# Two-layer sequence model: bidirectional state-space scan, convolution, pooling and MLP

A Trainium2 kernel in Tile, and a series of changes to it. Each change is traced through the code, then its result is given.

Layer 0 projects the normalised inputs into the PSUM banks `ux` and `uc`, evacuates them to `Z` and transposes them into `U`, whose partitions are (in-chunk time, channel) for 32 groups. Eight stages of four groups follow: `step_params` builds `GT`, `Er`, `Ei`, `Rt`, `Or`, `Oi` and `Kt` two stages ahead, and `step_main` forms chunk states on the PE, scans them on the Vector engine and writes `ysb`. `y_out` turns four stages of `ysb` into `nh` and `nl`, while `fill` slips the `vgt`, `conv` and `ada_rest` work between stages. Matrix products with split operands use a high and a low part in three matmuls. Tracked reads and writes, together with slot waits per tag (PSUM tags "s" 4, "c" 2, "m" 1, "n" 1), order all of it.

## The inputs

The reference program's inputs, by name, type and shape:

~~~text
x: float32 [1, 512, 1024]
c: float32 [1, 1024]
ctx: float32 [1, 256, 1024]
c_ctx: float32 [1024]
w_ada: float32 [2, 1024, 6144]
b_ada: float32 [2, 6144]
norm_mix_g: float32 [2, 1024]
norm_mlp_g: float32 [2, 1024]
w_in: float32 [1, 1024, 1536]
w_out: float32 [1, 1024, 1024]
s5_lam_re: float32 [1, 2, 32, 64]
s5_lam_im: float32 [1, 2, 32, 64]
s5_log_step: float32 [1, 2, 32]
s5_b_re: float32 [1, 2, 32, 64, 16]
s5_b_im: float32 [1, 2, 32, 64, 16]
s5_c_re: float32 [1, 2, 32, 16, 64]
s5_c_im: float32 [1, 2, 32, 16, 64]
s5_d: float32 [1, 512]
s5_w_glu: float32 [1, 512, 512]
conv_w: float32 [1, 31, 512]
conv_b: float32 [1, 512]
conv_ln_g: float32 [1, 512]
conv_ln_b: float32 [1, 512]
pool_w: float32 [1, 4, 256, 256]
pool_b: float32 [1, 4, 256]
pool_scale: float32 [1, 1024]
mlp_w1: float32 [2, 1024, 4096]
mlp_w2: float32 [2, 4096, 1024]
final_g: float32 [1024]
~~~

## The kernel

This version passes the check below. Parts that the changes do not touch are left out, as marked.

~~~python
import math
import numpy as np
import concourse.bass as bass
import concourse.tile as tile
from concourse import mybir
F32 = mybir.dt.float32
F32R = mybir.dt.float32r
I32 = mybir.dt.int32
AF = mybir.ActivationFunctionType
OP = mybir.AluOpType
PSUM = bass.MemoryType.PSUM
DRAM = bass.MemoryType.DRAM
D = 1024
L = 512
LC = 256
KT = 8
NG = 32
PH = 16
T = 8
NCH = L // T
NCC = LC // T
NJ = NCH + NCC
FF = 4096
EPS = 1e-6
CONVK = 31
WINS = (2, 4, 8, 16)
NLEV = 8
GQ = 4
NST = NG // GQ
VP = L + 31
X4 = L + 28
SLOT = 544
RING0 = (3, 2, 2)
RING1 = (4, 3, 3)
NTMP = 6
FILL = ("v0", "c0", "v1 v2", "c1 v3", "a2", "c2 a2", "a2", "a3 c3 a3", "")
NREST = (1, 1, 1, 1, 2, 2, 2, 2)
NB = 16
LB = 5
CORD = ((), (), (0,), (1,), (2, 3), (4, 5), (6,), (7,))
SLOTS = dict(e=7, g=4, cv=3)
HALF = (slice(0, L // 2), slice(L // 2, L))
POOLSRC = (slice(0, 264), slice(264, L))
# ... lines 44 to 49 left out
GELU_C = 2.0 * math.sqrt(2.0 / math.pi)
SM = {}
# ... lines 52 to 56 left out
SMW = _o
def body(tc, I, out, dbg=None):
    nc = tc.nc
    V, S, G, PE = nc.vector, nc.scalar, nc.gpsimd, nc.tensor
    dma = nc.sync.dma_start
    def tt(e, o, a, b, op):
        e.tensor_tensor(o, a, b, op=op)
    def mul(e, o, a, b):
        e.tensor_tensor(o, a, b, op=OP.mult)
    def add(e, o, a, b):
        e.tensor_tensor(o, a, b, op=OP.add)
    def sub(e, o, a, b):
        e.tensor_tensor(o, a, b, op=OP.subtract)
    def ts(o, a, s1, op0, s2=None, op1=None):
        if s2 is None:
            V.tensor_scalar(o, a, s1, None, op0=op0)
        else:
            V.tensor_scalar(o, a, s1, s2, op0=op0, op1=op1)
    def stt(o, a, s, b, op0, op1):
        V.scalar_tensor_tensor(o, a, s, b, op0=op0, op1=op1)
    def f(ap):
        return ap.bitcast(F32)
    def copy(e, o, a):
        if e is S:
            S.activation(o, a, AF.Copy)
        else:
            e.tensor_copy(o, a)
    def split(o_h, o_l, src, eh, el):
        copy(eh, o_h, src)
        sub(el, o_l, src, f(o_h))
    def mm3(ps, wh, wl, xh, xl, first, last):
        PE.matmul(ps, wh, xh, start=first, stop=False)
        PE.matmul(ps, wh, xl, start=False, stop=False)
        PE.matmul(ps, wl, xh, start=False, stop=last)
    with tc.tile_pool(name="persist", bufs=1) as P, tc.tile_pool(name="ps", bufs=1, space=PSUM) as PS:
        nh = P.tile([128, KT, L], F32R, name="nh")
        nl = P.tile([128, KT, L], F32R, name="nl")
        sm = P.tile([128, SMW], F32, name="sm")
        ident = P.tile([128, 128], F32, name="ident")
        ones = P.tile([128, 128], F32, name="ones")
        mod = P.tile([128, 2, 6, KT], F32, name="mod")
        def smv(n):
            o, w = SM[n]
            return sm[:, o:o + w]
# ... lines 101 to 103 left out
        def rsqrt_small(ps_ap, m, n, scale):
            x = P.tile([128, 4], F32, name="rs_x", tag="rs_x", bufs=2)[:m, :n]
            yi = P.tile([128, 4], I32, name="rs_y", tag="rs_y", bufs=2)[:m, :n]
            t = P.tile([128, 4], F32, name="rs_t", tag="rs_t", bufs=2)[:m, :n]
            y = f(yi)
            ts(x, ps_ap, scale, OP.mult, EPS, OP.add)
            ts(yi, x.bitcast(I32), -0.5, OP.mult, 1597463007.0, OP.add)
            for _ in range(3):
                mul(V, t, y, y)
                stt(t, x, -0.5, t, OP.mult, OP.mult)
                stt(y, t, 1.5, y, OP.add, OP.mult)
            return y
        def blocks(ntok):
            nj = -(-ntok // 128)
            while ntok % nj:
                nj += 1
            return nj, ntok // nj
# ... lines 121 to 134 left out
        def bank(nm, tag):
            return PS.tile([128, 512], F32, name=nm, tag=tag, bufs=dict(s=4, c=2, m=1, n=1)[tag])
        def tmp(nm, n=512, dt=F32):
            return P.tile([128, 512], dt, name=nm, tag="t", bufs=NTMP)[:, :n]
        def htile(nm, shape):
            return P.tile(shape, F32, name=nm, tag="H", bufs=1)
# ... lines 141 to 145 left out
        class Ring:
            def __init__(self, pool, bufs):
                self.pool, self.bufs = pool, bufs
            def raw(self, src, shape):
                w = self.pool.tile([128] + list(shape), F32, name="wraw", tag="wraw", bufs=self.bufs[0])
                dma(w, src)
                return w
            def get(self, src, shape, eh=S, el=V):
                w = self.raw(src, shape)
                wh = self.pool.tile([128] + list(shape), F32R, name="whi", tag="whi", bufs=self.bufs[1])
                wl = self.pool.tile([128] + list(shape), F32R, name="wlo", tag="wlo", bufs=self.bufs[2])
                split(wh, wl, w, eh, el)
                return wh, wl
        posr = smv("posr").rearrange("p (d r) -> p d r", d=4)
        posc = smv("posc").rearrange("p (d r) -> p d r", d=4)
        def load_x(t):
            for d0 in range(0, KT, 2):
                dma(t[:, d0:d0 + 2], I["xT"][:, d0:d0 + 2])
        def add_pos(e, t, d):
            hv = t[:, d].rearrange("p (r c) -> p r c", r=8)
            pe = posr[:, d, :, None] if d < 4 else posc[:, d - 4, None, :]
            add(e, hv, hv, pe.to_broadcast([128, 8, 64]))
        def sumsq(h, tk):
            n = tk.stop - tk.start
            acc = tmp("acc", n)
            for d in range(KT):
                if d == 0:
                    S.activation(acc, h[:, d, tk], AF.Square)
                else:
                    q = tmp("sq", n)
                    S.activation(q, h[:, d, tk], AF.Square)
                    add(V, acc, acc, q)
            return acc
        def norm_mod(h, tk, a, b):
            acc = sumsq(h, tk)
            n = tk.stop - tk.start
            R = bcast_rsqrt([acc], n, D)
            for d in range(KT):
                t = tmp("tn", n)
                mul(V, t, h[:, d, tk], R)
                yield d, t, a(d), b(d)
        def mlp_norm(h, l, tk):
            for d, t, a, b in norm_mod(h, tk, lambda d: mod[:, l, 4, d:d + 1], lambda d: mod[:, l, 3, d:d + 1]):
                S.activation(t, t, AF.Identity, bias=b, scale=a)
                split(nh[:, d, tk], nl[:, d, tk], t, V, G)
        def mixer0(P0):
            ring = Ring(P0, RING0)
            PG = P0.tile([128, 2, NG, T], F32, name="PG")
            PO = P0.tile([128, 2, NG, T], F32, name="PO")
            ph = P0.tile([128, 2, NLEV, NG], F32, name="ph")
            R8 = P0.tile([128, NG], F32, name="R8")
            EB = P0.tile([128, 2, NG, NB], F32, name="EB")
            Bb = P0.tile([128, 2, NG, PH], F32, name="Bb")
            Cc = P0.tile([128, 2, NG, PH], F32, name="Cc")
            dsk = P0.tile([PH, NG], F32, name="dsk")
            S2 = P0.tile([128, KT, 32], F32, name="S2")
            sel = P0.tile([128, 32], F32, name="sel")
            def w4(nm, tag, dt=F32, n=512):
                w = SLOT if tag == "cv" else 512
                return P0.tile([128, w], dt, name=nm, tag=tag, bufs=SLOTS[tag])[:, :n]
            lre = P0.tile([128, NG], F32, name="lre")
            lim = P0.tile([128, NG], F32, name="lim")
            lst = P0.tile([128, NG], F32, name="lst")
# ... lines 209 to 212 left out
            ctx = P0.tile([128, KT, LC], F32, name="ctx", tag="A")
            G.memset(S2, 0.0)
            cs = P0.tile([128, 2, KT], F32, name="cs")
# ... lines 216 to 219 left out
            def ada_half(src):
                r = []
                for i in range(2):
                    w = w4("wah", "g")
                    dma(w.rearrange("p (k m) -> p k m", m=128), src[:, 4 * i:4 * i + 4])
                    r += [w[:, k * 128:k * 128 + 128] for k in range(4)]
                return r
            def ada_full(src):
                w = ring.raw(src, [KT, 128])
                return [w[:, k] for k in range(KT)]
            def ada_pe(srcs, ld, tag="n"):
                n = len(srcs)
                ws = [l(src) for l, src in zip(ld, srcs)]
                def go():
                    ps = bank("ps_ada", tag)
                    for i, w in enumerate(ws):
                        for kt in (0, 2, 4, 6, 1, 3, 5, 7):
                            j = kt // 2
                            PE.matmul(ps[32 * j:32 * j + 32, i * 128:i * 128 + 128], S2[:, kt, :], w[kt],
                                      start=kt % 2 == 0, stop=kt % 2 == 1, tile_position=(0, 32 * j))
                    a = P0.tile([128, 256], F32, name="ada", tag="ada", bufs=1)[:, :n * 128]
                    copy(S, a, ps[:, 0:n * 128])
                    p2 = ps[:, 256:256 + 2 * n]
                    for i in range(n):
                        PE.matmul(p2[:, 2 * i:2 * i + 2], a[:, i * 128:i * 128 + 128], sel[:, 0:2], start=True, stop=True)
                    return p2.rearrange("p (m v) -> p m v", v=2)
                return go
            scr = P0.tile([128, NG * 128], F32, name="scr", tag="U")
            used = [0]
            def small(n=NG, dt=F32):
                r = scr[:, used[0]:used[0] + n]
                used[0] += n
                return r.bitcast(dt) if dt is not F32 else r
            sx = P0.tile([128, 2, L], F32, name="sx", tag="ysb")
            Rs = [small(L), small(LC)]
            def norm_x():
                for d in range(KT):
                    add_pos(EPOS[d], x0, d)
                    if d < 2:
                        S.activation(sx[:, d], x0[:, d], AF.Square)
                    else:
                        q = w4("sq", "cv")
                        S.activation(q, x0[:, d], AF.Square)
                        add(V, sx[:, d % 2], sx[:, d % 2], q)
                copy(S, Rs[0], bcast_rsqrt([sx[:, 0], sx[:, 1]], L, D))
            def norm_c():
                qs = []
                for d in range(0, KT, 2):
                    q = w4("sq", "cv")
                    S.activation(q.rearrange("p (a b) -> p a b", a=2), ctx[:, d:d + 2], AF.Square)
                    if qs:
                        add(G, qs[0], qs[0], q)
                    qs.append(q)
                copy(S, Rs[1], bcast_rsqrt([qs[0][:, 0:LC], qs[0][:, LC:2 * LC]], LC, D))
            Br_, Bi_ = (P0.tile([128, NG * PH], F32, name="Bx", tag="K2", bufs=2) for _ in range(2))
            ux = [bank("ux", "s") for _ in range(4)]
            uc = [bank("uc", "c") for _ in range(2)]
            ab = P0.tile([128, KT, 2, 2], F32, name="ab")
            adas, wus = {}, {}
# ... lines 279 to 291 left out
            def u_ada(d):
                p2 = adas[d]()
                bd = bada[:, 0].rearrange("p (m d) -> p m d", d=KT)[:, 0:2, d, None].to_broadcast([128, 2, 2])
                add(V, ab[:, d], p2, bd)
                ts(ab[:, d, 1], ab[:, d, 1], 1.0, OP.add, gv[:, 0, d:d + 1], OP.mult)
            whl = {}
            def u_mod(src, R, n, d, v, oh, ol):
                t = tmp("tn", n)
                mul(V, t, src, R)
                t2 = tmp("tm", n)
                S.activation(t2.rearrange("p (k c) -> p k c", k=T), t.rearrange("p (c k) -> p k c", k=T),
                             AF.Identity, bias=ab[:, d, 0, v:v + 1], scale=ab[:, d, 1, v:v + 1])
                split(oh, ol, t2, V, G)
            def u_mm(xh, xl, d, dst):
                wh, wl = whl[d]
                for i, ps in enumerate(dst):
                    ks = slice(128 * i, 128 * i + 128)
                    PE.matmul(ps, xh[:, ks], wh, start=d == 0, stop=False)
                    PE.matmul(ps, xh[:, ks], wl, start=False, stop=False)
                    PE.matmul(ps, xl[:, ks], wh, start=False, stop=d == KT - 1)
            def w_step(d):
                whl[d] = w4("wuh", "e", F32R), w4("wul", "e", F32R)
                split(*whl[d], wus[d], S, V)
            def x_step(d):
                u_mod(x0[:, d], Rs[0], L, d, 0, nh[:, d], nl[:, d])
                u_mm(nh[:, d], nl[:, d], d, ux)
            def c_step(d):
                c2 = w4("c2", "cv", F32R)
                ch, cl = c2[:, 0:LC], c2[:, LC:2 * LC]
                u_mod(ctx[:, d], Rs[1], LC, d, 1, ch, cl)
                u_mm(ch, cl, d, uc)
            def expm(x, n, e_out, em_out):
# ... lines 324 to 333 left out
                s = f(ki)
                if e_out is not None:
                    stt(e_out, p, 1.0, s, OP.add, OP.mult)
                if em_out is not None:
                    ts(em_out, s, -1.0, OP.add)
                    mul(V, p, p, s)
                    add(V, em_out, em_out, p)
            def cmul(e, orr, oi, ar, ai, br, bi, t):
                mul(e[0], orr, ar, br)
                mul(e[1], t, ai, bi)
                sub(e[2], orr, orr, t)
                mul(e[3], oi, ar, bi)
                mul(e[4], t, ai, br)
                add(e[5], oi, oi, t)
            dt_, a2, ea, em = small(), small(2 * NG), small(2 * NG), small(2 * NG)
            PW = small(2 * (T + 1) * NG).rearrange("p (r k q) -> p r k q", r=2, q=NG)
            def discretise():
                ts(lre, lre, -1e-4, OP.min)
                expm(lst, NG, dt_, None)
                mul(V, a2[:, 0:NG], lre, dt_)
                ts(a2[:, NG:2 * NG], a2[:, 0:NG], float(T), OP.mult)
                expm(a2, 2 * NG, ea, em)
                V.tensor_copy(R8, ea[:, NG:2 * NG])
                NA = 2 * NG
# ... lines 358 to 391 left out
                while n < T:
                    pr, pi = (PW[:, x, n][:, None, :].to_broadcast([128, n, NG]) for x in (0, 1))
                    cmul([V] * 6, PW[:, 0, n + 1:2 * n + 1], PW[:, 1, n + 1:2 * n + 1], PW[:, 0, 1:n + 1],
                         PW[:, 1, 1:n + 1], pr, pi, tpw[:, :n * NG].rearrange("p (a b) -> p a b", a=n))
# ... lines 396 to 409 left out
                for ri in range(2):
                    copy(S, PG[64:128, ri], PW[64:128, ri, 7::-1, :].rearrange("p a b -> p b a"))
                    copy(S, PG[0:64, ri], PW[0:64, ri, 0:8, :].rearrange("p a b -> p b a"))
                    copy(S, PO[0:64, ri], PW[0:64, ri, 1:9, :].rearrange("p a b -> p b a"))
                    copy(S, PO[64:128, ri], PW[64:128, ri, 8:0:-1, :].rearrange("p a b -> p b a"))
                return cfr, cfi
            def discretise_b(cfr, cfi):
                def bc(ap):
                    return ap[:, :, None].to_broadcast([128, NG, PH])
                def gh(t):
                    return t.rearrange("p (g h) -> p g h", g=NG)
                t = gh(w4("tb", "cv")[:, :512])
                cmul(E_B, Bb[:, 0], Bb[:, 1], gh(Br_), gh(Bi_), bc(cfr), bc(cfi), t)
            def phases():
                te = small(NG * NB // 2)
                G.memset(EB[:, 0, :, 0:1], 1.0)
                G.memset(EB[:, 1, :, 0:1], 0.0)
                n, lv = 1, 1
                while n < NB:
                    pr, pi = (ph[:, x, lv, :, None].to_broadcast([128, NG, n]) for x in (0, 1))
                    cmul(E_EB, EB[:, 0, :, n:2 * n], EB[:, 1, :, n:2 * n], EB[:, 0, :, 0:n], EB[:, 1, :, 0:n], pr, pi,
                         te[:, 0:NG * n].rearrange("p (q m) -> p q m", q=NG))
                    n *= 2
                    lv += 1
            def step_params(st):
                qs = slice(GQ * st, GQ * st + GQ)
                Or = P0.tile([128, GQ, T + 2, PH], F32, name="Or", tag="Or", bufs=2)
                Oi = P0.tile([128, GQ, T + 2, PH], F32, name="Oi", tag="Oi", bufs=2)
                def pk(ap):
                    return ap[:, qs, :, None].to_broadcast([128, GQ, T, PH])
                def hk(ap):
                    return ap[:, qs, None, :].to_broadcast([128, GQ, T, PH])
                def v4(t):
                    return t.rearrange("p (q k h) -> p q k h", q=GQ, k=T)
                gr = w4("gr", "g")
                gi = w4("gi", "g")
                t = v4(w4("tg", "g"))
                cmul(E_G[st], v4(gr), v4(gi), pk(PG[:, 0]), pk(PG[:, 1]), hk(Bb[:, 0]), hk(Bb[:, 1]), t)
                GT = P0.tile([128, GQ, 2, 128], F32, name="GT", tag="GT", bufs=1)
                for qp in range(GQ // 2):
                    ps = bank("ps_g", "m")
                    for q2 in range(2):
                        for ri in range(2):
                            qq = qp * 2 + q2
                            PE.transpose(ps[:, (q2 * 2 + ri) * 128:(q2 * 2 + ri + 1) * 128],
                                         (gr, gi)[ri][:, qq * 128:(qq + 1) * 128], ident)
                    copy(S, GT[:, qp * 2:qp * 2 + 2].rearrange("p a b c -> p (a b c)"), ps)
                Er = P0.tile([128, GQ, NJ], F32, name="Er", tag="Er", bufs=2)
                Ei = P0.tile([128, GQ, NJ], F32, name="Ei", tag="Ei", bufs=2)
                te = w4("te", "g")
                copy(S, Er[:, :, 0:NB], EB[:, 0, qs])
                copy(S, Ei[:, :, 0:NB], EB[:, 1, qs])
                n, lv = NB, LB
                while n < NJ:
                    m = min(n, NJ - n)
                    pr, pi = (ph[:, x, lv, qs][:, :, None].to_broadcast([128, GQ, m]) for x in (0, 1))
                    cmul(E_E[st], Er[:, :, n:n + m], Ei[:, :, n:n + m], Er[:, :, 0:m], Ei[:, :, 0:m], pr, pi,
                         te[:, 0:GQ * m].rearrange("p (q m) -> p q m", q=GQ))
                    n += m
                    lv += 1
                Rt = P0.tile([128, GQ, NJ], F32, name="Rt", tag="Rt", bufs=1)
                G.memset(Rt[:, :, 0:1], 0.0)
                copy(S, Rt[:, :, 1:NJ], R8[:, qs][:, :, None].to_broadcast([128, GQ, NJ - 1]))
                t = v4(w4("to", "g"))
                om = slice(1, T + 1)
                cmul(E_O[st], Or[:, :, om], Oi[:, :, om], pk(PO[:, 0]), pk(PO[:, 1]), hk(Cc[:, 0]), hk(Cc[:, 1]), t)
                S.activation(Oi[:, :, om], Oi[:, :, om], AF.Copy, scale=-1.0)
                for lo, x in ((0, 0), (64, T + 1)):
                    copy(S, Or[lo:lo + 64, :, x], Cc[lo:lo + 64, 0, qs])
                    S.activation(Oi[lo:lo + 64, :, x], Cc[lo:lo + 64, 1, qs], AF.Copy, scale=-1.0)
                kf, kb = bank("ps_k", "m"), bank("ps_k", "n")
                for qq in range(GQ):
                    q = GQ * st + qq
                    for lo, ps, t0 in ((0, kf, 0), (64, kb, 2)):
                        for ri, Ox in ((0, Or), (1, Oi)):
                            PE.matmul(ps[32 * qq:32 * qq + PH, 0:T * PH],
                                      Bb[lo:lo + 64, ri, q],
                                      Ox[lo:lo + 64, qq, t0:t0 + T].rearrange("p a b -> p (a b)"), start=ri == 0,
                                      stop=ri == 1, tile_position=(lo, 32 * qq))
                n = (T - 1) * PH
                stage = P0.tile([PH, GQ, 15 * PH], F32, name="stage", tag="stage", bufs=1)
                for qq in range(GQ):
                    r = slice(32 * qq, 32 * qq + PH)
                    copy(S, stage[:, qq, 0:n], kb[r, 0:n])
                    copy(S, stage[:, qq, n:], kf[r, 0:T * PH])
                    q = GQ * st + qq
                    stt(stage[:, qq, n:n + PH], ident[0:PH, 0:PH], dsk[:, q:q + 1], stage[:, qq, n:n + PH], OP.mult, OP.add)
                    add(V, stage[:, qq, n:n + PH], stage[:, qq, n:n + PH], kb[r, n:n + PH])
                Kt = P0.tile([128, GQ * T * PH], F32, name="Kt", tag="K2", bufs=2).rearrange("p (q m) -> p q m", q=GQ)
                for k in range(T):
                    dma(Kt[16 * k:16 * k + 16], stage[:, :, PH * k:PH * k + T * PH])
                return dict(Or=Or, Oi=Oi, Kt=Kt, GT=GT, Er=Er, Ei=Ei, Rt=Rt)
            def step_main(st, W, ysb):
                q0 = GQ * st
                vs = []
                for ri in range(2):
                    ps = bank("ps_v", "s")
                    for qq in range(GQ):
                        o = ps[:, qq * NJ:(qq + 1) * NJ]
                        g = W["GT"][:, qq, ri]
                        PE.matmul(o[0:64], g[:, 0:64], U[:, q0 + qq, 0:NJ], start=True, stop=True, tile_position=(0, 0))
                        PE.matmul(o[64:128], g[:, 64:128], U[:, q0 + qq, 127:31:-1], start=True, stop=True,
                                  tile_position=(0, 64))
                    vs.append(ps[:, 0:GQ * NJ].rearrange("p (q j) -> p q j", q=GQ))
                def wj(nm, n=NJ):
                    return w4(nm, "e")[:, 0:GQ * n].rearrange("p (q j) -> p q j", q=GQ)
                rr, ri_, tv, tw = wj("rr"), wj("ri"), wj("tv"), wj("tw")
                mul(V, rr, vs[0], W["Er"])
                mul(V, tv, vs[1], W["Ei"])
                add(E_RA[0], rr, rr, tv)
                mul(V, ri_, vs[1], W["Er"])
                mul(V, tw, vs[0], W["Ei"])
                sub(E_RA[1], ri_, ri_, tw)
                def fl(x):
                    return x.rearrange("p q j -> p (q j)")
                V.tensor_tensor_scan(fl(rr), fl(W["Rt"]), fl(rr), initial=0.0, op0=OP.mult, op1=OP.add)
                V.tensor_tensor_scan(fl(ri_), fl(W["Rt"]), fl(ri_), initial=0.0, op0=OP.mult, op1=OP.add)
                js = slice(NCC - 1, NJ - 1)
                sc = []
                for a, b, op, eh in (("Er", "Ei", OP.subtract, E_UA[0]), ("Ei", "Er", OP.add, E_UA[1])):
                    x, y, s_ = wj("ua", NCH), wj("ub", NCH), wj("sc", NCH)
                    mul(E_UM[0], x, W[a][:, :, js], rr[:, :, js])
                    mul(E_UM[1], y, W[b][:, :, js], ri_[:, :, js])
                    tt(eh, s_[0:64], x[0:64], y[0:64], op)
                    tt(eh, s_[64:128, :, NCH - 1::-1], x[64:128], y[64:128], op)
                    sc.append(s_)
                ps = bank("ps_y", "s")
                for i in range(GQ // 2):
                    for x in range(3):
                        for gh in range(2):
                            qq = i * 2 + gh
                            lh = (U[:, q0 + qq, NCC:NJ], sc[0][:, qq], sc[1][:, qq])[x]
                            rh = (W["Kt"][:, qq], W["Or"][:, qq, 1:T + 1].rearrange("p a b -> p (a b)"),
                                  W["Oi"][:, qq, 1:T + 1].rearrange("p a b -> p (a b)"))[x]
                            PE.matmul(ps[64 * gh:64 * gh + 64, i * 128:(i + 1) * 128], lh, rh, start=x == 0,
                                      stop=x == 2, tile_position=(0, 64 * gh))
                ni = GQ // 2
                i0 = (st % (NST // 2)) * ni
                S.activation(ysb[:, :, i0:i0 + ni].rearrange("p k i h -> p i k h"),
                             ps[:, 0:ni * 128].rearrange("p (i k h) -> p i k h", i=ni, k=T), AF.Copy)
            def y_out(bb, ysb):
                xs = [w4("yx", "e"), w4("yx", "e")]
                for k4 in range(2):
                    ps = bank("ps_t", "m")
                    for k in range(4):
                        PE.transpose(ps[:, k * 128:(k + 1) * 128],
                                     ysb[:, k4 * 4 + k].rearrange("p i h -> p (i h)"), ident)
                    for gh in range(2):
                        dst = xs[gh].rearrange("p (c k) -> p k c", k=T)[:, k4 * 4:k4 * 4 + 4]
                        src = ps.rearrange("p (k g c) -> p g k c", k=4, g=2)[:, gh]
                        copy(S, dst, src)
                for gh in range(2):
                    x = xs[gh]
                    t = tmp("ge")
                    S.activation(t, x, AF.Square)
                    ts(t, t, 0.044715, OP.mult, 1.0, OP.add)
                    mul(V, t, t, x)
                    S.activation(t, t, AF.Sigmoid, scale=GELU_C)
                    mul(V, t, t, x)
                    b = 2 * bb + gh
                    split(nh[:, b], nl[:, b], t, V, G)
            def vgt(j):
                pss = []
                for m in range(2):
                    wh, wl = ring.get(I["win_vg"][2 * j + m], [KT, 128], el=E_WL)
                    ps = bank("ps_vg", "c")
                    for kt in range(KT):
                        mm3(ps, wh[:, kt], wl[:, kt], nh[:, kt], nl[:, kt], kt == 0, kt == KT - 1)
                    pss.append(ps)
                sg = w4("sg", "cv")
                S.activation(sg, pss[0], AF.Sigmoid)
                vp = w4("vpad", "cv", n=VP)
                G.memset(vp[:, 0:15], 0.0)
                G.memset(vp[:, L + 15:VP], 0.0)
                mul(V, vp[:, 15:15 + L].rearrange("p (c k) -> p k c", k=T),
                    pss[1].rearrange("p (k c) -> p k c", k=T), sg.rearrange("p (k c) -> p k c", k=T))
                return vp
            def conv(j, vp):
                for cg in range(4):
                    for tap in range(4):
                        dma(x4[32 * tap:32 * tap + 32, cg], vp[32 * cg:32 * cg + 32, tap:tap + X4])
                ps = bank("ps_cv", "c")
                for tg in range(8):
                    for cg in range(4):
                        PE.matmul(ps[32 * cg:32 * cg + 32], CW[:, j, cg, tg], x4[:, cg, 4 * tg:4 * tg + L],
                                  start=tg == 0, stop=tg == 7, tile_position=(0, 32 * cg))
                c = cvt[:, 4 * X4 + j * L:4 * X4 + (j + 1) * L]
                S.activation(c, ps, AF.Identity, bias=cv[:, 0, j:j + 1])
                return c
            def conv_norm(cacc):
                s, t = w4("ln1", "e"), w4("ln2", "e")
                add(G, s, cacc[0], cacc[1])
                add(G, t, cacc[2], cacc[3])
                add(G, s, s, t)
                pm = bank("ps_mu", "n")
                PE.matmul(pm, ones, s, start=True, stop=True)
                mu = w4("mu", "e")
                S.activation(mu, pm, AF.Copy, scale=1.0 / 512)
# ... lines 608 to 610 left out
                for j in range(4):
                    if j == 0:
                        S.activation(s2, cacc[j], AF.Square)
                    else:
                        t = w4("ln4", "e")
                        S.activation(t, cacc[j], AF.Square)
                        add(V, s2, s2, t)
                R = bcast_rsqrt([s2], L, 512)
# ... lines 619 to 626 left out
            QS = []
# ... lines 628 to 634 left out
            norm_c()
            cf = None
            for d in range(1, KT):
                if d + 1 < KT:
# ... lines 639 to 643 left out
                    c_step(i)
                if d < KT:
                    x_step(d)
                if d == 2:
                    cf = discretise()
                if d == 3:
                    phases()
                    discretise_b(*cf)
            Z = P0.tile([96, NG, T, PH], F32, name="Z", tag="A")
            U = P0.tile([128, NG, 128], F32, name="U", tag="U")
            for i, ps in enumerate(ux):
                for k2 in range(2):
                    copy((V, S)[k2], Z[0:64, :, T - 1 - 2 * i - k2, :],
                         ps[64 * k2:64 * k2 + 64].rearrange("p (g h) -> p g h", g=NG))
            for i, ps in enumerate(uc):
                for k2 in range(4):
                    copy((V, S)[k2 % 2], Z[64:96, :, T - 1 - 4 * i - k2, :],
                         ps[32 * k2:32 * k2 + 32].rearrange("p (g h) -> p g h", g=NG))
            for g5 in range(0, NG, 4):
                ps = bank("ps_u", "smsmsmsm"[g5 // 4])
                for g in range(4):
                    PE.transpose(ps[:, g * 96:(g + 1) * 96], Z[:, g5 + g].rearrange("p k h -> p (k h)"),
                                 ident[0:96, 0:96])
                pv = ps[:, 0:384].rearrange("p (g j) -> p g j", g=4)
                us = U[:, g5:g5 + 4]
                copy(S, us[:, :, NCC:128], pv)
                copy(V, us[:, :, 0:NCC], pv[:, :, NCH:NJ])
            CW = htile("CW", [128, 4, 4, 8, 32])
            cvt = P0.tile([128, 4 * X4 + 4 * L], F32, name="cvt", tag="A")
            x4 = cvt[:, 0:4 * X4].rearrange("p (c t) -> p c t", c=4)
            cw = smv("cw").rearrange("p (j x) -> p j x", j=4)
            for j in range(4):
                mul(G, CW[:, j].rearrange("p a b c -> p (a b) c"), cw[:, j, :, None].to_broadcast([128, 32, 32]),
                    sel[:, None, :].to_broadcast([128, 32, 32]))
            def ada_rest(m, d):
                p2 = ada_pe([I["wada0b"][m - 2, d], I["wada0b"][m - 2, d + 1]], (ada_full, ada_full), "c")()
                add(V, mod[:, 0, m, d:d + 2], p2[:, :, 0], bada[:, 0, m * KT + d:m * KT + d + 2])
            rest = [(m, d) for m in (2, 3, 4) for d in range(0, KT, 2)]
            cacc = []
            vps = []
            def fill(what):
                for x in what.split():
                    if x[0] == "v":
                        vps.append(vgt(int(x[1])))
                    elif x[0] == "c":
                        cacc.append(conv(int(x[1]), vps[int(x[1])]))
                    else:
                        for _ in range(int(x[1])):
                            ada_rest(*rest.pop(0))
            for st in range(2):
                QS.append(step_params(st))
            for st in range(NST):
                if st % (NST // 2) == 0:
                    ysb = P0.tile([128, T, 8, PH], F32, name="ysb", tag="ysb", bufs=1)
                step_main(st, QS[st], ysb)
                if st + 2 < NST:
                    QS.append(step_params(st + 2))
                fill(FILL[st])
                if st % (NST // 2) == NST // 2 - 1:
                    y_out(st // (NST // 2), ysb)
            fill(FILL[NST])
            ts(mod[:, 0, 4], mod[:, 0, 4], 1.0, OP.add)
            mul(V, mod[:, 0, 4], mod[:, 0, 4], gv[:, 1])
            conv_norm(cacc)
            glu = []
            for j in range(4):
                wh, wl = ring.get(I["wglu"][j], [4, 128])
                ps = bank("ps_gl", "c")
                for kt in range(4):
                    mm3(ps, wh[:, kt], wl[:, kt], nh[:, kt], nl[:, kt], kt == 0, kt == 3)
                sg = w4("glu", "e")
                S.activation(sg, ps, AF.Sigmoid)
                glu.append(sg)
            for j in range(4):
                y = tmp("yg")
                add(V, y, f(nh[:, j]), f(nl[:, j]))
                mul(V, y, y, glu[j])
                split(nh[:, j], nl[:, j], y, V, G)
            h = htile("h", [128, KT, L])
            load_x(h)
            for d in range(KT):
                add_pos(G, h, d)
            for tk in HALF:
                n = tk.stop - tk.start
                for d in range(KT):
                    ps = bank("ps_o", "sc"[d % 2])[:, :n]
                    for part in (1, 0):
                        wh, wl = ring.get(I["wout"][d, part], [4, 128])
# ... lines 732 to 739 left out
        with tc.tile_pool(name="pre", bufs=1) as P0:
            EPOS = (V, V, V, G, V, V, V, G)
            E_G = [[V] * 6] * NST
            E_E = [[V] * 6] * NST
            E_O = [[G] * 6] * NST
            E_RA = [V, G]
            E_B = [G] * 6
            E_EB = [V] * 6
            E_PH = [V] * 6
            E_UM = [V, V]
            E_UA = [G, G]
            E_WL = V
            E_LN = [V, V, V, V]
            h = mixer0(P0)
        if dbg is not None and "dbg_h0" in dbg:
            dma(dbg["dbg_h0"], h)
        if dbg is not None and "stop0" in dbg:
            return
        with tc.tile_pool(name="main", bufs=1, reuse_waits="tile") as M:
            crow = M.tile([128, D], F32, name="crow", tag="junk")
            csil = M.tile([128, D], F32, name="csil")
            ring = Ring(M, RING1)
            jobs = []
            def ada_dve(l, m, d, idx):
                w = ring.raw(I["wadaT"][idx], [D])
                junk = M.tile([128, D], F32, name="junk", tag="junk", bufs=1)
                r = M.tile([128, 1], F32, name="adr", tag="adr", bufs=4)
                V.scalar_tensor_tensor(junk, w, 1.0, csil, op0=OP.mult, op1=OP.mult, accum_out=r)
                ts(mod[:, l, m, d:d + 1], r, bada[:, l, m * KT + d:m * KT + d + 1], OP.add)
            def run_jobs(n):
                for _ in range(n):
                    if jobs:
                        jobs.pop(0)()
            def big(nm, shape, dt=F32R):
                return M.tile([128, 8 * 528], dt, name=nm, tag=nm[:2], bufs=2)[:, 0:math.prod(shape)].rearrange(
                    "p (%s) -> p %s" % ((" ".join("abcdef"[:len(shape)]),) * 2),
                    **dict(zip("abcdef", shape)))
            hid = {}
            def up(l, q, tk=slice(0, L)):
# ... lines 779 to 782 left out
                for i in range(8):
                    wh, wl = ring.get(I["w1"][l, q * 8 + i], [KT, 128])
                    ps = bank("ps_1", "sc"[i % 2])[:, :n]
                    for kt in range(KT):
                        mm3(ps, wh[:, kt], wl[:, kt], nh[:, kt, tk], nl[:, kt, tk], kt == 0, kt == KT - 1)
                    t = M.tile([128, 512], F32, name="rl", tag="rl", bufs=3)[:, :n]
# ... lines 789 to 792 left out
            def down(l, q, tk=slice(0, L)):
                n = tk.stop - tk.start
                hh, hl = hid[q]
                for d in range(KT):
                    wh, wl = ring.get(I["w2"][l, q, d], [8, 128])
                    ps = bank("ps_2", "sc"[d % 2])[:, :n]
                    for i in range(8):
                        mm3(ps, wh[:, i], wl[:, i], hh[:, i, tk], hl[:, i, tk], i == 0, i == 7)
                    stt(h[:, d, tk], ps, mod[:, l, 5, d:d + 1], h[:, d, tk], OP.mult, OP.add)
                    run_jobs(1)
            def mlp_mid(l):
                hidden_order = ((up, 1), (down, 0), (up, 2), (down, 1), (up, 3), (down, 2))
                for fn, q in hidden_order:
                    fn(l, q)
                    if fn is down:
                        del hid[q]
            def fin_sc(l, m, gi):
                ts(mod[:, l, m], mod[:, l, m], 1.0, OP.add)
                mul(V, mod[:, l, m], mod[:, l, m], gv[:, gi])
            gs = M.tile([128, 2, KT], F32, name="gs")
            def fin_pool():
                mul(V, gs[:, 0], mod[:, 1, 2], smv("psc"))
                mul(V, gs[:, 1], gs[:, 0], smv("pb"))
            mlp_norm(h, 0, HALF[1])
            up(0, 0, HALF[0])
            up(0, 0, HALF[1])
            dma(crow, I["crow"].to_broadcast([128, D]))
            S.activation(csil, crow, AF.Sigmoid)
            mul(V, csil, csil, crow)
# ... lines 822 to 834 left out
            def pool_half(src_tk, tk):
                n = tk.stop - tk.start
                for d, t, a, b in norm_mod(h, src_tk, lambda d: mod[:, 1, 1, d:d + 1], lambda d: mod[:, 1, 0, d:d + 1]):
# ... lines 838 to 846 left out
                    while w < win:
                        width -= w
                        nxt = M.tile([128, 272], F32, name="xs", tag="xs", bufs=4)[:, :width]
# ... lines 850 to 854 left out
                    stt(y, cur, 1.0 / win, x0, OP.mult, OP.subtract)
                    ne, o = (left, 0) if tk.start == 0 else (right, n - right)
                    if ne:
                        tm = M.tile([128, 8], F32, name="pe", tag="pe", bufs=2)[:, :ne]
                        mul(V, tm, cur[:, o:o + ne], edge(gi, 0 if tk.start == 0 else 1, ne, cnt))
                        sub(V, y[:, o:o + ne], tm, x0[:, o:o + ne])
                    split(nh[:, d, tk], nl[:, d, tk], y, V, G)
                for gi in range(4):
                    wh, wl = pw[:, 0, gi], pw[:, 1, gi]
                    for m in range(2):
                        d = 2 * gi + m
                        ps = bank("ps_p", "mn"[d % 2])[:, :n]
                        for k2 in range(2):
                            mm3(ps, wh[:, m, k2], wl[:, m, k2], nh[:, 2 * gi + k2, tk], nl[:, 2 * gi + k2, tk],
                                k2 == 0, k2 == 1)
                        stt(h[:, d, tk], ps, gs[:, 0, d:d + 1], h[:, d, tk], OP.mult, OP.add)
            E_P = [V] * KT
# ... lines 872 to 881 left out
            for tk in HALF:
# ... lines 883 to 885 left out
                R = bcast_rsqrt([acc], n, D)
# ... lines 887 to 890 left out
EDGE = {0: (0, 0, 0), 1: (1, 3, 0), 2: (4, 8, 0), 3: (11, 19, 0)}
def edge(gi, side, n, cnt):
    base = EDGE[gi][side]
    return cnt[:, base:base + n]
def edge_table():
    tab = np.zeros(32, np.float32)
    for gi, win in enumerate(WINS):
        left = win // 2
        right = win - 1 - left
        for t in range(left):
            tab[EDGE[gi][0] + t] = 1.0 / (min(t + right, L - 1) - max(t - left, 0) + 1)
        for i in range(right):
            t = L - right + i
            tab[EDGE[gi][1] + i] = 1.0 / (min(t + right, L - 1) - max(t - left, 0) + 1)
    return tab
def pos_tables():
    quarter = D // 4
    omega = (1.0 / (10000.0 ** (np.arange(quarter, dtype=np.float32) / quarter))).astype(np.float32)
    def emb(n):
        ang = np.arange(n, dtype=np.float32)[:, None] * omega[None, :]
        e = np.concatenate([np.sin(ang), np.cos(ang)], axis=-1).astype(np.float32)
        return np.ascontiguousarray(e.T.reshape(4, 128, n).transpose(1, 0, 2)).reshape(128, 4 * n)
    return emb(8), emb(64)
def layout(inp):
    a = {k: np.asarray(v) for k, v in inp.items()}
    X = {}
    def feat(v):
        return v.reshape(-1, 128).T
# ... lines 919 to 947 left out
    def lanes(v):
        return v[0][:, perm].transpose(0, 2, 1).reshape(128, NG)
# ... lines 950 to 952 left out
    def bl(v):
        return v[0][:, perm].transpose(0, 2, 1, 3).reshape(128, NG * PH)
    def cl(v):
        return v[0][:, perm].transpose(0, 3, 1, 2).reshape(128, NG, PH)
# ... lines 957 to 964 left out
def kernel(**inputs):
# ... lines 966 to 969 left out
    X = layout(inputs)
    arrays, aps = {}, {}
    for name, v in X.items():
        arrays[f"in_{name}"] = v
        aps[name] = nc.dram_tensor(f"in_{name}", v.shape, mybir.dt.from_np(v.dtype), kind="ExternalInput").ap()
    o = nc.dram_tensor("out_0", (128, KT, L), F32, kind="ExternalOutput").ap()
# ... lines 976 to 981 left out
~~~

## The check

Each version is built for the chip and then run in the instruction-level simulator with its race detector on. The run must end, and the outputs must be finite and agree with the reference within bounds. A version can fail by a data race (a PSUM bank conflict among them), a semaphore race, a deadlock, NaN or inf, wrong values, a read of memory that it has not written, or a refusal by the build. The simulator fills memory that was never written with NaN and refuses most reads of bytes that still belong to an earlier tile. Tile gives a tile its slot at its first write; tiles of one tag take their slots in the order in which the code first writes them, while other ready work may be reordered; a deadlock over slots is found when the kernel is built.

## Change 1, to the kernel above

This one passes the check and is taken as given; a later change starts from it.

~~~diff
--- before.py
+++ after.py
@@ -433,8 +433,13 @@
                     lv += 1
             def step_params(st):
                 qs = slice(GQ * st, GQ * st + GQ)
-                Or = P0.tile([128, GQ, T + 2, PH], F32, name="Or", tag="Or", bufs=2)
-                Oi = P0.tile([128, GQ, T + 2, PH], F32, name="Oi", tag="Oi", bufs=2)
+                if st % 3 == 2:
+                    Or, Oi = (hslice(2 * CWN + i * OW, OW).rearrange("p (q t h) -> p q t h", q=GQ, t=T + 2) for i in range(2))
+                    Kt = hslice(2 * CWN + 2 * OW, GQ * T * PH)
+                else:
+                    Or, Oi = (P0.tile([128, GQ, T + 2, PH], F32, name=n, tag=n, bufs=2) for n in ("Or", "Oi"))
+                    Kt = P0.tile([128, GQ * T * PH], F32, name="Kt", tag="K2", bufs=2)
+                Kt = Kt.rearrange("p (q m) -> p q m", q=GQ)
                 def pk(ap):
                     return ap[:, qs, :, None].to_broadcast([128, GQ, T, PH])
                 def hk(ap):
@@ -550,7 +555,7 @@
             def y_out(bb, ysb):
                 xs = [w4("yx", "e"), w4("yx", "e")]
                 for k4 in range(2):
-                    ps = bank("ps_t", "m")
+                    ps = bank("ps_t", "s")
                     for k in range(4):
                         PE.transpose(ps[:, k * 128:(k + 1) * 128],
                                      ysb[:, k4 * 4 + k].rearrange("p i h -> p (i h)"), ident)
@@ -588,10 +593,13 @@
                 for cg in range(4):
                     for tap in range(4):
                         dma(x4[32 * tap:32 * tap + 32, cg], vp[32 * cg:32 * cg + 32, tap:tap + X4])
+                CW = hslice(j % 2 * CWN, CWN).rearrange("p (a b c) -> p a b c", a=4, b=8)
+                mul(G, CW.rearrange("p a b c -> p (a b) c"), cw[:, j, :, None].to_broadcast([128, 32, 32]),
+                    sel[:, None, :].to_broadcast([128, 32, 32]))
                 ps = bank("ps_cv", "c")
                 for tg in range(8):
                     for cg in range(4):
-                        PE.matmul(ps[32 * cg:32 * cg + 32], CW[:, j, cg, tg], x4[:, cg, 4 * tg:4 * tg + L],
+                        PE.matmul(ps[32 * cg:32 * cg + 32], CW[:, cg, tg], x4[:, cg, 4 * tg:4 * tg + L],
                                   start=tg == 0, stop=tg == 7, tile_position=(0, 32 * cg))
                 c = cvt[:, 4 * X4 + j * L:4 * X4 + (j + 1) * L]
                 S.activation(c, ps, AF.Identity, bias=cv[:, 0, j:j + 1])
@@ -668,13 +676,14 @@
                 us = U[:, g5:g5 + 4]
                 copy(S, us[:, :, NCC:128], pv)
                 copy(V, us[:, :, 0:NCC], pv[:, :, NCH:NJ])
-            CW = htile("CW", [128, 4, 4, 8, 32])
+            hx = htile("hx", [128, KT * L])
+            CWN = 4 * 8 * 32
+            OW = GQ * (T + 2) * PH
+            def hslice(o, n):
+                return hx[:, o:o + n]
             cvt = P0.tile([128, 4 * X4 + 4 * L], F32, name="cvt", tag="A")
             x4 = cvt[:, 0:4 * X4].rearrange("p (c t) -> p c t", c=4)
             cw = smv("cw").rearrange("p (j x) -> p j x", j=4)
-            for j in range(4):
-                mul(G, CW[:, j].rearrange("p a b c -> p (a b) c"), cw[:, j, :, None].to_broadcast([128, 32, 32]),
-                    sel[:, None, :].to_broadcast([128, 32, 32]))
             def ada_rest(m, d):
                 p2 = ada_pe([I["wada0b"][m - 2, d], I["wada0b"][m - 2, d + 1]], (ada_full, ada_full), "c")()
                 add(V, mod[:, 0, m, d:d + 2], p2[:, :, 0], bada[:, 0, m * KT + d:m * KT + d + 2])
@@ -690,14 +699,14 @@
                     else:
                         for _ in range(int(x[1])):
                             ada_rest(*rest.pop(0))
-            for st in range(2):
+            for st in range(3):
                 QS.append(step_params(st))
             for st in range(NST):
                 if st % (NST // 2) == 0:
                     ysb = P0.tile([128, T, 8, PH], F32, name="ysb", tag="ysb", bufs=1)
                 step_main(st, QS[st], ysb)
-                if st + 2 < NST:
-                    QS.append(step_params(st + 2))
+                if st + 3 < NST:
+                    QS.append(step_params(st + 3))
                 fill(FILL[st])
                 if st % (NST // 2) == NST // 2 - 1:
                     y_out(st // (NST // 2), ysb)
~~~

## Change 2, to the kernel above

~~~diff
--- before.py
+++ after.py
@@ -690,7 +690,7 @@
                     else:
                         for _ in range(int(x[1])):
                             ada_rest(*rest.pop(0))
-            for st in range(2):
+            for st in range(3):
                 QS.append(step_params(st))
             for st in range(NST):
                 if st % (NST // 2) == 0:
~~~

The change makes the loop ahead of the stage loop call `step_params` for three stages instead of two, and leaves the stage loop as it was. Two things are to be checked: whether `QS[st]` holds the parameters of stage `st` at every `step_main` call, and whether the tiles of `GT`, `Er`, `Or` and `K2` can each get a slot in code order without a cycle of waits.

The first loop fills `QS[0]` to `QS[2]` with stages 0, 1 and 2. `QS.append(step_params(st + 2))` at `st` 0 then appends stage 2 again as `QS[3]`, and every later entry is one stage behind its index. From `st` 3 on the parameters are wrong, but that fault needs a run; slots are settled at build.

Entries now lie three ahead. At `st` 3 the call for `QS[6]` puts its first `ps_g` in the one "m" bank. The copy out needs `GT`, one slot, held by `QS[5]` until `step_main(5)` has filled both its `ps_v` banks.

`y_out(0)` comes later in the code, so `ps_t` gets "m" only after that `ps_g`. The `yx` tiles are filled from `ps_t` and precede `rr` of `step_main(4)` in tag "e". Hence both `ps_v` of `step_main(4)` stay unread and its `ps_y`, begun with `U` and `Kt`, stays open: three of four "s" slots. The first `ps_v` of `step_main(5)` takes the fourth; the second waits, so `GT` is never freed and the circle closes.

Verdict: it deadlocks.

Result: the version deadlocked.

~~~text
DeadlockException: Deadlock detected!
Tile Rt_1862 (needed by I-1863, InstMemset from kernel.py::471) is waiting for a slot of tag 'Rt' (without tag= or offset=, a tile's tag is its name) of pool 'pre' (bufs=1); all of that tag's slots are held by Rt_1648.
Tile Ei_2140 (needed by I-2143, InstActivation from kernel.py::81) is waiting for a slot of tag 'Ei' (without tag= or offset=, a tile's tag is its name) of pool 'pre' (bufs=2); all of that tag's slots are held by Ei_1626, Ei_1840.
Tile Er_2139 (needed by I-2142, InstActivation from kernel.py::81) is waiting for a slot of tag 'Er' (without tag= or offset=, a tile's tag is its name) of pool 'pre' (bufs=2); all of that tag's slots are held by Er_1625, Er_1839.
[cut]
~~~

## Change 3, on top of change 1

~~~diff
--- before.py
+++ after.py
@@ -500,7 +500,6 @@
                     q = GQ * st + qq
                     stt(stage[:, qq, n:n + PH], ident[0:PH, 0:PH], dsk[:, q:q + 1], stage[:, qq, n:n + PH], OP.mult, OP.add)
                     add(V, stage[:, qq, n:n + PH], stage[:, qq, n:n + PH], kb[r, n:n + PH])
-                Kt = P0.tile([128, GQ * T * PH], F32, name="Kt", tag="K2", bufs=2).rearrange("p (q m) -> p q m", q=GQ)
                 for k in range(T):
                     dma(Kt[16 * k:16 * k + 16], stage[:, :, PH * k:PH * k + T * PH])
                 return dict(Or=Or, Oi=Oi, Kt=Kt, GT=GT, Er=Er, Ei=Ei, Rt=Rt)
~~~

The change removes the second allocation of `Kt` in `step_params`, so the DMAs from `stage` fill the `Kt` bound at the top, in `hx` for every third stage and in `K2` otherwise. Two things are to be checked: whether the `Kt` slice of `hx` is disjoint from the `CW`, `Or` and `Oi` slices, and whether each reuse of a `Kt` buffer follows the last `step_main` read of its earlier contents.

`hslice(2 * CWN + 2 * OW, GQ * T * PH)` starts at 2048 + 1280 = 3328 and spans 512 columns, to 3840 of 4096. `CW` lies below 2048, `Or` in [2048, 2688) and `Oi` in [2688, 3328). The `Kt` slice shares no column with them.

The slice is used by stages 2 and 5. `step_params(5)` is called at `st` 2, after `step_main(2)` has issued its `ps_y` matmuls on `W["Kt"]`, and tracked accesses hold the DMAs from `stage` behind those reads. Eight DMAs of 16 partitions fill all 128 rows, so nothing of stage 2 remains.

The other stages take the two `K2` slots in the order 0, 1, 3, 4, 6, 7, after `Br_` and `Bi_`, which `discretise_b` reads before the stages. Stage 3 waits for stage 0, 4 for 1, 6 for 3 and 7 for 4. Each such call `step_params(st + 3)` stands after `step_main(st)`, the last reader of the buffer it takes. A `K2` wait thus points to main work already earlier in the code, and `stage`, with one slot, is freed by these DMAs in turn.

Verdict: it passes the check.

Result: the version passed the check.

## Change 4, to the kernel above

~~~diff
--- before.py
+++ after.py
@@ -653,11 +653,11 @@
             U = P0.tile([128, NG, 128], F32, name="U", tag="U")
             for i, ps in enumerate(ux):
                 for k2 in range(2):
-                    copy((V, S)[k2], Z[0:64, :, T - 1 - 2 * i - k2, :],
+                    copy((V, S)[k2], Z[0:64, :, 2 * i + k2, :],
                          ps[64 * k2:64 * k2 + 64].rearrange("p (g h) -> p g h", g=NG))
             for i, ps in enumerate(uc):
                 for k2 in range(4):
-                    copy((V, S)[k2 % 2], Z[64:96, :, T - 1 - 4 * i - k2, :],
+                    copy((V, S)[k2 % 2], Z[64:96, :, 4 * i + k2, :],
                          ps[32 * k2:32 * k2 + 32].rearrange("p (g h) -> p g h", g=NG))
             for g5 in range(0, NG, 4):
                 ps = bank("ps_u", "smsmsmsm"[g5 // 4])
~~~

The change stores the evacuated `ux` and `uc` blocks in `Z` in ascending order of the in-chunk time index instead of descending order. Two things are to be checked: whether the partition order this gives `U` matches the row order of `Kt` as the DMAs from `stage` build it, and whether it matches the order of powers in `PG` from which `GT` is formed.

`t2` is laid out with column k*64 + c for the main sequence, so rows 64*k2 onward of `ux[i]` hold in-chunk time 2i + k2; in `uc[i]` blocks of 32 rows hold time 4i + k2. With the new index, block m of the partitions of `U` holds time m. In `stage`, slots 0 to 6 are `kb` with powers 7 down to 1, slot 7 is lag 0 with `dsk`, and slots 8 to 14 are `kf` lags 1 to 7. The DMA gives row block m of `Kt` the slots m to m+7, so output time k meets lag m + k - 7. Input time m needs lag k - m, which is the same only if 2m = 7. No block matches: time 0 to time 0 takes slot 0, not slot 7.

`PG[0:64]` takes `PW[0:64, ri, 0:8]`, so row block m of the forward half of `GT` carries power m. An input at time m must decay by 7 - m to the chunk's end. The backward half carries 7 - m, where m is needed.

Both the local term and the chunk states are therefore time-reversed within every chunk of eight, and the output has wrong values.

Verdict: it gives wrong values.

Result: the version gave wrong values.

~~~text
output 0 (1, 512, 1024): relative error 1.553e-01 (under 2e-2 is asked for); farthest at (0, 251, 643): -5.599346160888672 for -15.522358894348145
~~~

## Change 5, on top of change 3

~~~diff
--- before.py
+++ after.py
@@ -554,7 +554,7 @@
             def y_out(bb, ysb):
                 xs = [w4("yx", "e"), w4("yx", "e")]
                 for k4 in range(2):
-                    ps = bank("ps_t", "s")
+                    ps = bank("ps_t", "m")
                     for k in range(4):
                         PE.transpose(ps[:, k * 128:(k + 1) * 128],
                                      ysb[:, k4 * 4 + k].rearrange("p i h -> p (i h)"), ident)
~~~

The change allocates the `ps_t` bank in `y_out` from PSUM tag "m", which has one buffer, instead of tag "s". Two things are to be checked: whether `ps_t` can get the "m" bank after the `ps_g` and `ps_k` tiles of the `step_params` call ahead of it without a cycle through `GT`, and whether the "e" tiles `yx` are written without holding up those that `step_main` needs.

At `st` 3 the code calls `step_params(6)`, then `fill`, then `y_out(0)`. Tag "m" has one bank, so its order is two `ps_g` and one `ps_k` of stage 6, then `ps_t`. The first `ps_g` is released by the copy into `GT` of stage 6. `GT` has one slot, held by stage 5 until `step_main(5)` has run the matmuls for both `ri`, each into its own `ps_v` of tag "s".

The `yx` tiles are first written from `ps_t`. In tag "e" they precede `rr`, `ri_`, `tv` and `tw` of `step_main(4)`, which must be written after them. So both `ps_v` banks of `step_main(4)` stay unread, and its `ps_y`, begun with `U` and `Kt`, cannot finish without `sc`.

Those three hold three of the four "s" slots, and the first `ps_v` of `step_main(5)` holds the fourth. Its second `ps_v` waits for `step_main(4)`, which waits for `yx`, then `ps_t`, then the "m" bank under `ps_g` of stage 6, then `GT` of stage 5, which that second `ps_v` would free. The circle is closed, and the build cannot place the slots.

Verdict: it deadlocks.

Result: the version deadlocked.

~~~text
DeadlockException: Deadlock detected!
Tile h_3329 (needed by I-3330, InstDMACopy from kernel.py::163) is waiting for a slot of tag 'H' of pool 'persist' (bufs=1); all of that tag's slots are held by hx_986.
Tile Rt_1854 (needed by I-1855, InstMemset from kernel.py::476) is waiting for a slot of tag 'Rt' (without tag= or offset=, a tile's tag is its name) of pool 'pre' (bufs=1); all of that tag's slots are held by Rt_1642.
Tile Ei_2132 (needed by I-2135, InstActivation from kernel.py::81) is waiting for a slot of tag 'Ei' (without tag= or offset=, a tile's tag is its name) of pool 'pre' (bufs=2); all of that tag's slots are held by Ei_1620, Ei_1832.
[cut]
~~~
